# A change to a kernel

A Trainium2 kernel in raw Bass. Each change is traced through the code before it is run; then its result is given, and at the end why.

## The inputs

From the reference program:

~~~python
D_MODEL = 1024
BATCH = 1
SEQ = 256
DEPTH = 1
DEC_BATCH = 1
DEC_SEQ = 1024
PAST_LEN = 512
GRID_W = 64
HEAD_DIM = 128
N_HEADS = D_MODEL // HEAD_DIM
N_KV_HEADS = N_HEADS // 4
Q_BLOCK = 128
ROPE_THETA = 10000.0
ATTN_W = N_HEADS * HEAD_DIM
KV_W = N_KV_HEADS * HEAD_DIM
POOL_WINDOWS = (2, 4, 8, 16)
POOL_GROUPS = len(POOL_WINDOWS)
POOL_W = D_MODEL // 2
POOL_GC = POOL_W // POOL_GROUPS
IN_W = ATTN_W + 2 * KV_W + POOL_W + 2 * D_MODEL
N_EXP_GROUPS = 4
EXP_PER_GROUP = 4
N_EXPERTS = N_EXP_GROUPS * EXP_PER_GROUP
TOP_K = 2
D_EXPERT = 256
EPS = 1e-6
kernel_name = "hybrid_diffusion_prefix_gqa_pool_hiermoe_step"
_drawn_inputs = setup_inputs
def setup_inputs(seed: int = 0) -> dict:
    key = jax.random.key(seed)
    ks = jax.random.split(key, 26)
    f32 = jnp.float32
    nrm = lambda k, shape, s: jax.random.normal(k, shape, f32) * s
    return {
        'x_prompt': nrm(ks[0], (BATCH, SEQ, D_MODEL), 1.0),
        'x_sample': nrm(ks[1], (DEC_BATCH, DEC_SEQ, D_MODEL), 1.0),
        'cache_k': nrm(ks[2], (DEC_BATCH, DEPTH, PAST_LEN, N_KV_HEADS, HEAD_DIM), 1.0),
        'cache_v': nrm(ks[3], (DEC_BATCH, DEPTH, PAST_LEN, N_KV_HEADS, HEAD_DIM), 1.0),
        'c': nrm(ks[4], (DEC_BATCH, D_MODEL), 1.0),
        'c_ctx': nrm(ks[5], (D_MODEL,), 1.0),
        'norm1_g': 1.0 + nrm(ks[6], (DEPTH, D_MODEL), 0.02),
        'norm2_g': 1.0 + nrm(ks[7], (DEPTH, D_MODEL), 0.02),
        'w_ada': nrm(ks[8], (DEPTH, D_MODEL, 6 * D_MODEL), 0.5 * D_MODEL ** -0.5),
        'b_ada': nrm(ks[9], (DEPTH, 6 * D_MODEL), 0.02),
        'w_in': nrm(ks[10], (DEPTH, D_MODEL, IN_W), D_MODEL ** -0.5),
        'q_norm_g': 1.0 + nrm(ks[11], (DEPTH, HEAD_DIM), 0.02),
        'k_norm_g': 1.0 + nrm(ks[12], (DEPTH, HEAD_DIM), 0.02),
        'w_pool': nrm(ks[13], (DEPTH, POOL_GROUPS, POOL_GC, POOL_GC), POOL_GC ** -0.5),
        'pool_scale': 1.0 + nrm(ks[14], (DEPTH, POOL_W), 0.02),
        'w_branch_a': nrm(ks[15], (DEPTH, ATTN_W, D_MODEL), ATTN_W ** -0.5),
        'w_branch_b': nrm(ks[16], (DEPTH, POOL_W, D_MODEL), POOL_W ** -0.5),
        'w_out': nrm(ks[17], (DEPTH, D_MODEL, D_MODEL), D_MODEL ** -0.5),
        'w_router_group': nrm(ks[18], (DEPTH, D_MODEL, N_EXP_GROUPS), D_MODEL ** -0.5),
        'w_router_expert': nrm(ks[19], (DEPTH, D_MODEL, N_EXPERTS), D_MODEL ** -0.5),
        'w_exp_gate': nrm(ks[20], (DEPTH, N_EXPERTS, D_MODEL, D_EXPERT), D_MODEL ** -0.5),
        'w_exp_up': nrm(ks[21], (DEPTH, N_EXPERTS, D_MODEL, D_EXPERT), D_MODEL ** -0.5),
        'w_exp_down': nrm(ks[22], (DEPTH, N_EXPERTS, D_EXPERT, D_MODEL), D_EXPERT ** -0.5),
        'final_norm_g': 1.0 + nrm(ks[23], (D_MODEL,), 0.02),
    }
def setup_inputs(seed=0):
    import zlib
    import numpy as np
    out = dict(_drawn_inputs(seed))
    spreads = {}
    factors = {'cache_k': 8.0,
     'cache_v': 8.0,
     'norm1_g': 2.887,
     'norm2_g': 5.567,
     'q_norm_g': 8.0,
     'k_norm_g': 3.092,
     'pool_scale': 8.0,
     'final_norm_g': 2.902}
    for name, (base, spread) in spreads.items():
        noise = np.random.default_rng([zlib.crc32(name.encode()), seed]).standard_normal(out[name].shape)
        drawn = base * np.exp(spread * noise) if base else spread * noise
        out[name] = __import__('jax').numpy.asarray(drawn.astype(out[name].dtype))
    for name, factor in factors.items():
        out[name] = (out[name] * factor).astype(out[name].dtype)
    return out
~~~

## The kernel

This version passes the check below. Parts that the changes do not touch are left out, as marked.

~~~python
from collections import namedtuple
from contextlib import ExitStack
import numpy as np
import concourse.bass as bass
from concourse import mybir
ALU = mybir.AluOpType
ACT = mybir.ActivationFunctionType
AX = mybir.AxisListType
F32 = mybir.dt.float32
F32R = mybir.dt.float32r
I32 = mybir.dt.int32
P = 128
D = 1024
CTX, LAT, PAST = 256, 1024, 512
TOK = CTX + LAT
TILES = TOK // P
CTX_TILES = CTX // P
# ... lines 18 to 23 left out
EG, EPG, NE, FE = 4, 4, 16, 256
# ... lines 25 to 36 left out
HOME, T = 2, 80
FILLS = -(-TOK // T)
HOMES = HOME * NE
WHOLE = float(3 << 22)
SPARE = max(min(k * -(-(TOK - HOME * T) // T), (2 * TOK - (HOME * T - T + 1) * k) // T) for k in range(1, NE + 1))
SLOTS = HOMES + SPARE
# ... lines 43 to 46 left out
    def step(self, ins):
        ins.then_inc(self.sem, 1)
        self.n += 1
        self.eng.wait_ge(self.sem, self.extra + self.n)
# ... lines 51 to 55 left out
def build(nc, io, last_block=99):
    with ExitStack() as ctx:
        base = (nc.sbuf_base + 31) // 32 * 32
        def at(name, shape, dt, off):
            return nc.alloc_sbuf_tensor_at(name, shape, dt, offset=base + off)
# ... lines 61 to 65 left out
        KB = 1024
        RA, RHL, RKV, RW, RS, RC = 0, 40 * KB, 120 * KB, 176 * KB, 200 * KB, 205 * KB
        psum = ctx.enter_context(nc.psum_tensor("psum", [P, 4096], F32))
# ... lines 69 to 172 left out
        with nc.Block() as block:
            @block.sync
            def _(sp):
# ... lines 176 to 191 left out
                def load_w(n):
                    sp.wait_ge(s["w_lo1"], n)
                    sp.dma_start(w_raw[:], io["w_in"][bass.ds(n, 1)].rearrange("o p k n -> p (o k) n")).then_inc(s["w_in0"], 16)
                def load_ada(n, j):
# ... lines 196 to 199 left out
                    sp.dma_start(adaT[j][:], io["w_adaT"][bass.ds(2 * n + j - 8, 1)].rearrange("o p m k -> p (o m) k")).then_inc(s[f"ada_in{j}"], 16)
# ... lines 201 to 216 left out
                def store_gate(i, j):
                    sp.wait_ge(s[f"gate_r{j}"], i + 1)
                    sp.dma_start(io["gates"][bass.ds(2 * i + j, 1)].rearrange("o p n -> p (o n)"), gst[j][:]).then_inc(s[f"gate_st{j}"], 16)
# ... lines 220 to 598 left out
            def _(pool):
                def split(n, j):
                    pool.wait_ge(s[f"w_hi{j}"], n + 1)
                    nc.gpsimd.tensor_tensor(w_lo[j][:], w_raw[:, :, j * P:(j + 1) * P], w_hi[j][:], ALU.subtract).then_inc(s[f"w_lo{j}"], 1)
# ... lines 603 to 617 left out
                def k_low(j):
                    pool.wait_ge(s["k_hi"], j + 1)
                    nc.gpsimd.tensor_tensor(kT_lo[:, j, 0:TOK], kraw[j][:], kT_hi[:, j, 0:TOK], ALU.subtract).then_inc(s["k_lo"], 1)
# ... lines 621 to 628 left out
                def short_split(z):
# ... lines 630 to 637 left out
                    nc.gpsimd.tensor_tensor(sq_lo[:], q, sq_hi[:], ALU.subtract).then_inc(s["s_q"], 1)
                for z in range(SHORTS + 1):
                    short_split(z)
                    if z == 0:
                        pool.wait_ge(s["cache_hi"], 1)
                        nc.gpsimd.tensor_tensor(kT_lo[:, :, TOK:KEYS], kc_raw[:], kT_hi[:, :, TOK:KEYS], ALU.subtract).then_inc(s["cache_lo"], 1)
            @block.vector
            def _(dve):
# ... lines 646 to 691 left out
                def low(k):
                    dve.wait_ge(s["h_hi_r"], k + 1)
                    nc.vector.tensor_tensor(h_lo[:, k, :], h_full[:, k, :], h_hi[:, k, :], ALU.subtract).then_inc(s["h_lo_r"], 1)
                def first_split(j):
                    dve.wait_ge(s[f"w_hi{j}"], 1)
                    nc.vector.tensor_tensor(w_lo[j][:], w_raw[:, :, j * P:(j + 1) * P], w_hi[j][:], ALU.subtract).then_inc(s[f"w_lo{j}"], 1)
# ... lines 698 to 833 left out
                def short_norm(z):
                    dve.wait_ge(s["s_exped"], GRP * (z + 1))
                    own.step(nc.vector.reciprocal(short_inv[:], short_sum[:]))
                    nc.vector.tensor_tensor(sprob[:], sprob[:], short_inv[:].unsqueeze(2).broadcast_to([P, GRP, CTX]), ALU.mult).then_inc(s["s_normed"], 1)
# ... lines 838 to 887 left out
        gt2_row = [at(f"gt2_row{q}", [P, KC, P], F32, RA + (16 + 4 * q) * KB) for q in range(2)]
# ... lines 889 to 938 left out
        def over_units(eng, prologue, step, epilogue, own=None, per=0, merge_weights=lambda: None):
# ... lines 940 to 963 left out
        def routed(name, shape, dt=F32):
# ... lines 965 to 969 left out
        def early_routed(name, shape, dt=F32):
# ... lines 971 to 978 left out
        either = early_routed("either", [P, TILES, NE], F32R)
# ... lines 980 to 983 left out
        hotT = early_routed("hotT", [P, 2, TILES, HOMES], F32R)
        assert e_at[0] <= RHL
        hot_e = [at(f"hot_e{c}", [P, EARLY, T], F32R, RHL + (40 + 8 * c) * KB) for c in range(2)]
        full = at("full", [P, TILES, NE], F32, RHL + 51 * KB)
# ... lines 988 to 997 left out
        above = routed("above", [P, 2, TILES, HOMES])
        hotB = routed("hotB", [P, 2 * TILES, T], F32R)
        hotW = routed("hotW", [P, 2 * TILES, 2, HOMES], F32R)
        above_s = at("above_s", [P, 2 * TILES, SPARE], F32, RA)
        hotT_s = at("hotT_s", [P, 2 * TILES, SPARE], F32R, RA + 3 * KB)
        hotW_s = at("hotW_s", [P, 2 * TILES, 2, SPARE], F32R, RA + 6 * KB)
        w_hi_top = routed("w_hi_top", [P, 2 * TILES], F32R)
        w_lo_top = routed("w_lo_top", [P, 2 * TILES])
        id_sum = routed("id_sum", [P, HOMES])
        trash = routed("trash", [P, HOMES])
        assert r_at[0] <= RC
        k_at = [RHL + 56 * KB]
        def kept(name, shape, dt):
            k_at[0] += (4 * int(np.prod(shape[1:])) + 31) // 32 * 32
            return at(name, shape, dt, k_at[0] - (4 * int(np.prod(shape[1:])) + 31) // 32 * 32)
        ids = kept("ids", [P, SLOTS], I32)
        wrow = kept("wrow", [P, SPARE], I32)
        n_spare = kept("n_spare", [P, 1], I32)
        out_ids = kept("out_ids", [P, SLOTS], I32)
        w_slot = kept("w_slot", [P, SLOTS], F32)
        w_top = kept("w_top", [P, 2, TILES], F32)
        chosen = kept("chosen", [P, 2, TILES, NE], F32)
# ... lines 1020 to 1027 stand in the diff
        for n, w in ROUTE_TABLES:
            tabs[n] = route[:, o:o + w]
            o += w
        for n in "g_max e_sum e_dif e_w mask ranks onehot ids_ps weights_ps rows dve_c".split():
            s["r_" + n] = sem("b4_" + n)
        gu_raw = [at(f"gu_raw{q}", [P, 2, KC, 2 * P], F32, RA + 16 * q * KB) for q in range(2)]
        gu_lo = [at(f"gu_lo{q}", [P, 2, KC, 2 * P], F32R, RA + 16 * q * KB) for q in range(2)]
        gu_hi = [at(f"gu_hi{q}", [P, 2, KC, 2 * P], F32R, RKV + 16 * q * KB) for q in range(2)]
        dn_hi = [at(f"dn_hi{q}", [P, 2, D], F32R, RKV + (32 + 8 * q) * KB) for q in range(2)]
        dn_raw = [at(f"dn_raw{q}", [P, 2, D], F32, RKV + (48 + 8 * q) * KB) for q in range(2)]
        dn_lo = [at(f"dn_lo{q}", [P, 2, D], F32R, RKV + (48 + 8 * q) * KB) for q in range(2)]
# ... lines 1039 to 1047 stand in the diff
        hid_lo = [at(f"hid_lo{q}", [P, 2, 2 * T], F32R, (RW + 22 * KB, RS)[q]) for q in range(2)]
        x_s = at("x_s", [P, KC, T], F32, RW + 8 * KB)
        sig_s, hid_s = (at(n, [P, 2, P], F32, RHL + o * KB) for n, o in (("sig_s", 48), ("hid_s", 49)))
        hidT_s = at("hidT_s", [P, 2, T], F32, RHL + 50 * KB)
        x_row = [kept(f"x_row{j}", [P, 1], I32) for j in range(2)]
        y_row = [kept(f"y_row{j}", [P, 1], I32) for j in range(2)]
        w_gu = io["w_gu"].rearrange("(e p) (c k n) -> e p c k n", p=P, k=KC, n=2 * P)
        w_dn = io["w_dn"].rearrange("(e p) (k n) -> e p k n", p=P, n=D)
        XT_PS, GU_PS, HT_PS, Y_PS = 2048, ((0, 512), (1024, 1536)), 1024, 3072
        def at_start(e, r):
            return isinstance(e, int) and e < 2 and r
        def turned_at(o):
            return psum[:, o:o + 1024].rearrange("p (b n) -> p b n", n=512)[:, :, 0:4 * T].rearrange("p b (k t) -> p b k t", t=T)
        x_turned = turned_at(XT_PS)
# ... lines 1062 to 1070 left out
        def over_experts(eng, step, own=None, per=0):
# ... lines 1072 to 1082 left out
        def later(e, n):
            return not isinstance(e, int) or e >= n
        def more(e, n):
            return not isinstance(e, int) or e + n < NE
# ... lines 1087 to 1095 left out
        BY_PE = (0, 1, 2, 3, 4, 6, 8)
        BY_DVE = [t for t in range(TILES) if t not in BY_PE]
        def total(t):
            return psum[:, 1024 * (t % 4):1024 * (t % 4) + D]
# ... lines 1100 to 1103 left out
        with nc.Block() as block:
            @block.sync
            def _(sp):
# ... lines 1107 to 1204 left out
                def load_gu(e, q, c):
                    sp.wait_ge(s["e_gu"], 2 * e + c - 3)
                    sp.dma_start(gu_raw[q][:, c], w_gu[bass.ds(e, 1), :, c].rearrange("o p k n -> p (o k) n")).then_inc(s[f"e_gu_in{q}{c}"], 16)
                def load_dn(e, q):
                    sp.wait_ge(s["e_down"], 2 * e - 2)
                    sp.dma_start(dn_raw[q][:], w_dn[bass.ds(e, 1)].rearrange("o p k n -> p (o k) n")).then_inc(s[f"e_dn_in{q}"], 16)
                def step(e, q):
                    if more(e, 2):
                        load_gu(e + 2, q, 0)
                        load_gu(e + 2, q, 1)
                    if later(e, 1) and more(e, 1):
                        load_dn(e + 1, 1 - q)
# ... lines 1217 to 1221 left out
                for q in range(2):
                    sp.dma_start(gt2_row[q][:], row_of("gt2", q)).then_inc(s["f_rows"], 16)
# ... lines 1224 to 1232 left out
            def _(pool):
                def split(x, w=None):
# ... lines 1235 to 1247 left out
                    nc.gpsimd.tensor_tensor(q_lo[x.par][:], q, q_hi[x.par][:], ALU.subtract).then_inc(s["a_q_lo_r"], 1)
                def step(w, x, n, second=False):
                    if n is not None:
                        split(n, w)
# ... lines 1252 to 1256 left out
                for j in range(2):
                    pool.wait_ge(s["r_rows"], j + 1)
                    pass_wait(pool)
                    nc.gpsimd.indirect_dma_start(xg[j][0:T, :], None, io["h2d"], bass.IndirectOffsetOnAxis(x_row[j][0:T, :], 0)).then_inc(s[f"e_xg{j}"], 16)
                own = Tally(pool, s["e_pool_c"])
                def load_x(e, r):
                    pool.wait_ge(s["e_turned"], 2 * e + r - 1)
                    pass_wait(pool)
                    own.step(nc.gpsimd.tensor_copy(x_row[r][0:T, :], (out_ids if later(e, 2) else ids)[0:T, bass.ds(2 * e + r, 1)]))
                    pass_wait(pool)
                    nc.gpsimd.indirect_dma_start(xg[r][0:T, :], None, io["h2d"], bass.IndirectOffsetOnAxis(x_row[r][0:T, :], 0),
                                                 bounds_check=TOK - 1, oob_is_err=False).then_inc(s[f"e_xg{r}"], 16)
                def add_y(e, r):
                    pool.wait_ge(s["e_y"], 2 * e + r + 1)
                    own.step(nc.gpsimd.tensor_copy(y_row[r][0:T, :], out_ids[0:T, bass.ds(2 * e + r, 1)]))
                    pass_wait(pool)
                    nc.gpsimd.indirect_dma_start(io["y_sum"], bass.IndirectOffsetOnAxis(y_row[r][0:T, :], 0), yst[r][0:T, :], None,
                                                 compute_op=ALU.add).then_inc(s[f"e_y_st{r}"], 16)
                def step(e, q):
                    if more(e, 2):
                        load_x(e + 2, 0)
                        load_x(e + 2, 1)
                    if later(e, 1):
                        add_y(e - 1, 0)
                        add_y(e - 1, 1)
                pool.wait_ge(s["a_fill"], 16 * (TILES + 3))
                pool.wait_ge(s["r_rows"], 4)
# ... lines 1284 to 1292 stand in the diff
                    nc.gpsimd.dma_start(route[:], io["route"]).then_inc(s["o_in"], 16)
                    pool.wait_ge(s["r_rows"], 6)
                    with pool.Fori(0, SPARE) as i:
                        own.enter(i, 3)
                        pass_wait(pool)
                        own.step(nc.gpsimd.tensor_copy(x_row[0][0:T, :], ids[0:T, bass.ds(i + HOMES, 1)]))
                        own.step(nc.gpsimd.tensor_copy(x_row[1][:], wrow[:, bass.ds(i, 1)]))
                        for dst, rows, index in ((xg[0][0:T, :], io["h2d"], x_row[0][0:T, :]),
# ... lines 1301 to 1303 left out
                            nc.gpsimd.indirect_dma_start(dst, None, rows, bass.IndirectOffsetOnAxis(index, 0)).then_inc(s["o_in"], 16)
                        own.step(nc.gpsimd.tensor_copy(y_row[0][0:T, :], out_ids[0:T, bass.ds(i + HOMES, 1)]))
                        pool.wait_ge(s["o_y"], i + 1)
                        pass_wait(pool)
                        nc.gpsimd.indirect_dma_start(io["y_sum"], bass.IndirectOffsetOnAxis(y_row[0][0:T, :], 0), yst[0][0:T, :], None,
# ... lines 1309 to 1315 left out
            def _(pe):
                def head(x, g):
# ... lines 1318 to 1324 left out
                    elif g == 1:
                        pe.wait_ge(s["c_gate1"], 1)
                    elif g:
# ... lines 1328 to 1338 left out
                def values(x, c):
                    b, g = c % 3, c // 3
                    m, last = uses(x, g), c == x.keys // P - 1
# ... lines 1342 to 1378 left out
                def step(w, x, n, second=False):
                    for g in range(GRP):
                        block_(w, g)
                        if g < GRP - 1:
                            head(x, g + 1)
                    if n is not None:
                        head(n, 0)
                    tail(w)
# ... lines 1387 to 1523 left out
                def slot_weights(c):
                    pe.wait_ge(s["r_onehot"], 4)
                    for t in range(TILES):
                        hot = hot_e[c][:, t, :] if t < EARLY else hot_l[:, c, t - EARLY, :]
                        mm = pe.matmul(psum[0:T, WEIGHTS:WEIGHTS + 2 * HOMES], hot, hotW[:, c * TILES + t, :, :].rearrange("p n s -> p (n s)"),
# ... lines 1529 to 1531 left out
                def turn(e, r):
                    pe.wait_ge(s[f"e_xg{r}"], 16 * e + 16)
                    if at_start(e, 1):
                        if e:
                            pe.wait_ge(s["e_x_lo"], r + 1)
                        elif r:
# ... lines 1538 to 1540 left out
                    dst = turned_at(Y_PS if at_start(e, r) else XT_PS)
# ... lines 1542 to 1544 left out
                def gate_up(e, q, c):
# ... lines 1546 to 1548 left out
                    if later(e, 1):
                        pe.wait_ge(s["e_gu_s"], 2 * e + c - 1)
                    elif c == 0:
# ... lines 1552 to 1563 left out
                def down(e, q, r):
                    pe.wait_ge(s["e_dn_hi"], e + 1)
                    pe.wait_ge(s["e_dn_lo"], e + 1)
                    pe.wait_ge(s["e_hid_hi"], 2 * e + 2)
                    pe.wait_ge(s["e_hid_lo"], 2 * e + 2)
                    o = Y_PS if more(e, 1) else (Y_PS, 0)[r]
                    if later(e, 1) and o:
                        pe.wait_ge(s["e_y"], 2 * e + r)
                    elif r and o:
                        pe.wait_ge(s["e_y"], 1)
                    for n, (x, w) in enumerate(((hid_hi, dn_hi), (hid_hi, dn_lo), (hid_lo, dn_hi))):
                        for h in range(2):
                            for c in range(2):
                                mm = pe.matmul(psum[0:T, o + 512 * h:o + 512 * (h + 1)], x[q][:, c, r * T:(r + 1) * T], w[q][:, c, 512 * h:512 * (h + 1)],
                                               start=(n == 0 and c == 0), stop=(n == 2 and c == 1))
                    mm.then_inc(s["e_down"], 1)
                def step(e, q):
                    if later(e, 2) and more(e, 1):
                        turn(e + 1, 0)
                    gate_up(e, q, 0)
                    if not later(e, 2):
                        turn(e + 1, 0)
                    if later(e, 1):
                        down(e - 1, 1 - q, 0)
                    if more(e, 1):
                        turn(e + 1, 1)
                    gate_up(e, q, 1)
                    if later(e, 1):
                        down(e - 1, 1 - q, 1)
# ... lines 1593 to 1596 left out
                over_experts(pe, step)
                down(NE - 1, 1, 0)
# ... lines 1599 to 1605 stand in the diff
                        mm = pe.matmul(psum[0:T, WEIGHTS:WEIGHTS + 2 * SPARE], hotB[:, c, :], hotW_s[:, c, :, :].rearrange("p n s -> p (n s)"),
                                       start=(c == 0), stop=(c == 2 * TILES - 1))
                    mm.then_inc(s["r_ids_ps"], 1)
                    with pe.Fori(0, SPARE) as i:
# ... lines 1610 to 1623 left out
                        for h in range(2):
                            for c in range(2):
                                mm = pe.matmul(psum[0:T, Y_PS + 512 * h:Y_PS + 512 * (h + 1)], hidT_s[:, c, :], dn_raw[0][:, c, 512 * h:512 * (h + 1)],
# ... lines 1627 to 1629 left out
                def residual(t):
                    if t >= 4:
                        pe.wait_ge(s["f_normed"], t - 3)
                    if t in BY_DVE:
# ... lines 1634 to 1643 stand in the diff
                    pe.wait_ge(s["f_gated"], t + 1)
                    for h in (0, 512):
                        mm = pe.matmul(total(t)[:, h:h + 512], ident[:], y[t][:, h:h + 512], start=False, stop=True)
                    mm.then_inc(s["f_sum"], 1)
# ... lines 1648 to 1667 stand in the diff
            def _(act):
                def head(x, g):
# ... lines 1670 to 1687 left out
                def step(w, x, n, second=False):
                    for g in range(GRP):
                        high(w, 3 * g + 1)
                        high(w, 3 * g + 2)
                        if g < GRP - 1:
                            high(w, 3 * g + 3)
                            head(x, g + 1)
                        if second:
                            v_high(1, g)
                    row(w)
                    if n is not None:
                        head(n, 0)
                    high(x, 0)
# ... lines 1701 to 1782 left out
                def x_high(e, q, r):
                    act.wait_ge(s["e_turned"], 2 * e + r + 1)
                    if later(e, 2):
                        act.wait_ge(s["e_gu"], 2 * e - 2)
                    nc.scalar.copy(xT[q][:, :, r * T:(r + 1) * T].rearrange("p (b k) t -> p b k t", b=2),
                                   turned_at(Y_PS if at_start(e, r) else XT_PS)).then_inc(s["e_x_hi"], 1)
# ... lines 1789 to 1794 left out
                def from_low(e, c):
                    act.wait_ge(s["e_gu"], 2 * e + c + 1)
                    if later(e, 1):
                        act.wait_ge(s["e_gu_s"], 2 * e + c - 1)
                    nc.scalar.copy(gu_x[c][:], products(c)[:, :, 2 * T:4 * T]).then_inc(s["e_gu_x"], 1)
                def sigmoid(e, c):
                    act.wait_ge(s["e_gu_s"], 2 * e + c + 1)
                    if later(e, 1):
                        act.wait_ge(s["e_hid"], 2 * e + c - 1)
                    nc.scalar.activation(sig[c][:], gu_s[c][:, 0, :], ACT.Sigmoid).then_inc(s["e_sig"], 1)
                def hidden_high(e, q, c):
                    act.wait_ge(s["e_hid"], 2 * e + c + 1)
                    if later(e, 2):
                        act.wait_ge(s["e_down"], 2 * e - 2)
                    nc.scalar.copy(hid_hi[q][:, c, :], hid[c][:]).then_inc(s["e_hid_hi"], 1)
                def y_out(e, r):
                    act.wait_ge(s["e_down"], 2 * e + r + 1)
                    if later(e, 1):
                        act.wait_ge(s[f"e_y_st{r}"], 16 * e)
                    nc.scalar.mul(yst[r][0:T, :], psum[0:T, Y_PS:Y_PS + D], w_slot[0:T, bass.ds(2 * e + r, 1)]).then_inc(s["e_y"], 1)
                def step(e, q):
                    if later(e, 1) and more(e, 1):
                        x_high(e + 1, 1 - q, 0)
                    if more(e, 1):
                        gu_high(e + 1, 1 - q, 0)
                    from_low(e, 0)
                    if not later(e, 1):
                        x_high(1, 1, 0)
                        x_high(1, 1, 1)
                    sigmoid(e, 0)
                    hidden_high(e, q, 0)
                    if later(e, 1):
                        y_out(e - 1, 0)
                        if more(e, 1):
                            x_high(e + 1, 1 - q, 1)
                    if more(e, 1):
                        gu_high(e + 1, 1 - q, 1)
                    dn_high(e, q)
                    from_low(e, 1)
                    sigmoid(e, 1)
                    hidden_high(e, q, 1)
                    if later(e, 1):
                        y_out(e - 1, 1)
# ... lines 1838 to 1843 stand in the diff
                        act.wait_ge(s["o_turned"], i + 1)
                        nc.scalar.copy(x_s[:].rearrange("p (b k) t -> p b k t", b=2), x_turned).then_inc(s["o_xT"], 1)
# ... lines 1846 to 1850 left out
                        nc.scalar.mul(yst[0][0:T, :], psum[0:T, Y_PS:Y_PS + D], w_slot[0:T, bass.ds(i + HOMES, 1)]).then_inc(s["o_y"], 1)
# ... lines 1852 to 1855 left out
                for t in range(TILES):
                    act.wait_ge(s["f_sum"], t + 1)
                    nc.scalar.activation(junk[t % 2][:], total(t), ACT.Square, accum_out=ssq[:, t:t + 1]).then_inc(s["f_sq"], 1)
# ... lines 1859 to 1862 left out
            def _(dve):
# ... lines 1864 to 1875 left out
                def low(x, c):
                    b, g = c % 3, c // 3
                    dve.wait_ge(s[f"a_t_hi{b}"], uses(x, g) + 1)
                    nc.vector.tensor_tensor(pT_lo[b][g % 2][:], psum[:, TP + 512 * b:TP + 512 * b + 512], pT_hi[b][g % 2][:],
                                            ALU.subtract).then_inc(s[f"a_t_lo{b}"], 1)
# ... lines 1881 to 1890 left out
                def v_low(kv, g):
                    v = split_rows(kv, g)
                    dve.wait_ge(s["a_v_hi"], GRP * kv + g + 1)
                    nc.vector.tensor_tensor(v_lo[v], vals[v], v_hi[v], ALU.subtract).then_inc(s["a_v_lo"], 1)
                def step(w, x, n, second=False):
                    for g in range(GRP):
                        low(w, 3 * g + 1)
                        if g < GRP - 1:
                            head(x, g + 1)
                        elif n is not None:
                            head(n, 0)
                        low(w, 3 * g + 2)
                        if g < GRP - 1:
                            low(w, 3 * g + 3)
                        if second:
                            v_low(1, g)
                    inverse_sums(x)
                    out(w)
                    low(x, 0)
# ... lines 1910 to 1918 left out
                def pool_low(k):
                    dve.wait_ge(s["m_pl_hi"], k + 1)
                    nc.vector.tensor_tensor(pool_lo[:, k, :], pool_raw[k][:], pool_hi[:, k, :], ALU.subtract).then_inc(s["m_pl_lo"], 1)
# ... lines 1922 to 1929 left out
                def merge_weights():
                    for q in range(2):
                        dve.wait_ge(s["m_b_hi"], q + 1)
                        nc.vector.tensor_tensor(wb_lo[q][:], wb_raw[q][:], wb_hi[q][:], ALU.subtract).then_inc(s["m_b_lo"], 1)
# ... lines 1934 to 1942 left out
                def h_low(c):
                    dve.wait_ge(s["m_at_hi"], c + 1)
                    tt(h_lo[:, c, :], qT[:, c, :], h_hi[:, c, :], ALU.subtract).then_inc(s["m_at_lo"], 1)
                def b_low(n):
                    dve.wait_ge(s["m_b_hi"], n + 1)
                    tt(wb_lo[n % 4][:], wb_raw[n % 4][:], wb_hi[n % 4][:], ALU.subtract).then_inc(s["m_b_lo"], 1)
                def a_low(n):
                    dve.wait_ge(s["m_a_hi"], n + 1)
                    tt(wa_lo[n % 2][:], wa_raw[n % 2][:], wa_hi[n % 2][:], ALU.subtract).then_inc(s["m_a_lo"], 1)
# ... lines 1952 to 1964 left out
                def wo_low(k):
                    dve.wait_ge(s["m_wo_hi"], k + 1)
                    tt(wo_lo[k][:], wo_raw[k][:], wo_hi[k][:], ALU.subtract).then_inc(s["m_wo_lo"], 1)
# ... lines 1968 to 1981 left out
                def low(t, n, ks=slice(0, KC)):
                    dve.wait_ge(s["m_mh"], n)
                    tt(ml[t % 2][:, ks, :], merged[:, ks, t * P:(t + 1) * P], mh[t % 2][:, ks, :], ALU.subtract).then_inc(s["m_ml"], 1)
# ... lines 1985 to 2111 left out
                own.step(nc.vector.tensor_copy(id_sum[0:T, :], psum[0:T, IDS:IDS + HOMES]))
                dve.sem_inc(s["r_rows"], 1)
                def split_weights():
                    own.step(nc.vector.tensor_copy(w_hi_top[:], w_top[:].rearrange("p c t -> p (c t)")))
                    own.step(tt(w_lo_top[:], w_top[:].rearrange("p c t -> p (c t)"), w_hi_top[:], ALU.subtract))
                split_weights()
                for c in range(2):
                    own.step(tt(halves(above[:])[:, c, :, 1, :], chosen[:, c], full[:], ALU.mult))
                    own.step(tt(halves(above[:])[:, c, :, 0, :], chosen[:, c], halves(above[:])[:, c, :, 1, :], ALU.subtract))
                ab = [P, 2 * TILES, HOMES]
                above_ = above[:].rearrange("p c t n -> p (c t) n")
                own.step(tt(hotW[:, :, 0, :], above_, w_hi_top[:].unsqueeze(2).broadcast_to(ab), ALU.mult))
                tt(hotW[:, :, 1, :], above_, w_lo_top[:].unsqueeze(2).broadcast_to(ab), ALU.mult).then_inc(s["r_onehot"], 1)
                own.step(ts(ids[0:T, 0:HOMES], id_sum[0:T, :], -1.0, 0.0, ALU.add, ALU.max))
# ... lines 2126 to 2130 left out
                own.step(nc.vector.scalar_tensor_tensor(trash[0:T, :], id_sum[0:T, :], 0.0, tabs["trash"][0:T, 0:HOMES], ALU.is_equal, ALU.mult))
                own.step(nc.vector.scalar_tensor_tensor(out_ids[0:T, 0:HOMES], id_sum[0:T, :], -1.0, trash[0:T, :], ALU.add, ALU.add))
                def slot_table():
                    own.step(tt(fills[:], count[:].unsqueeze(2).broadcast_to([P, NE, FILLS]),
                                tabs["tile0"].unsqueeze(1).broadcast_to([P, NE, FILLS]), ALU.is_gt))
                    own.step(nc.vector.reduce_sum(n_tiles[:], fills[:], AX.X))
                    own.step(tt(sums[:], tabs["upto"].rearrange("p (e f) -> p e f", f=NE), n_tiles[:].unsqueeze(1).broadcast_to([P, NE, NE]), ALU.mult))
# ... lines 2138 to 2140 left out
                    own.step(nc.vector.tensor_copy(w_slot[0:T, 0:HOMES], psum[0:T, WEIGHTS:WEIGHTS + HOMES]))
                    own.step(tt(w_slot[0:T, 0:HOMES], w_slot[0:T, 0:HOMES], psum[0:T, WEIGHTS + HOMES:WEIGHTS + 2 * HOMES], ALU.add))
                    dve.sem_inc(s["r_rows"], 1)
# ... lines 2144 to 2163 stand in the diff
                    dve.wait_ge(s["e_x_hi"], 2 * e + r + 1)
                    hi, lo = (xT[q][:, :, (r + d) * T:(r + d + 1) * T].rearrange("p (b k) t -> p b k t", b=2) for d in (0, 2))
                    tt(lo, turned_at(Y_PS if at_start(e, r) else XT_PS), hi, ALU.subtract).then_inc(s["e_x_lo"], 1)
                def gu_low(e, q, c):
                    dve.wait_ge(s["e_gu_hi"], 2 * e + c + 1)
                    tt(gu_lo[q][:, c], gu_raw[q][:, c], gu_hi[q][:, c], ALU.subtract).then_inc(s["e_gu_lo"], 1)
                def dn_low(e, q):
                    dve.wait_ge(s["e_dn_hi"], e + 1)
                    tt(dn_lo[q][:], dn_raw[q][:], dn_hi[q][:], ALU.subtract).then_inc(s["e_dn_lo"], 1)
                def hidden(e, c):
                    dve.wait_ge(s["e_gu_x"], 2 * e + c + 1)
                    if later(e, 1):
# ... lines 2176 to 2181 left out
                    if later(e, 1):
                        dve.wait_ge(s["e_hid_lo"], 2 * e + c - 1)
                    tt(hid[c][:], gu_s[c][:, 1, :], sig[c][:], ALU.mult).then_inc(s["e_hid"], 1)
                def hidden_low(e, q, c):
                    dve.wait_ge(s["e_hid_hi"], 2 * e + c + 1)
                    tt(hid_lo[q][:, c, :], hid[c][:], hid_hi[q][:, c, :], ALU.subtract).then_inc(s["e_hid_lo"], 1)
                def step(e, q):
                    if later(e, 1) and more(e, 1):
                        x_low(e + 1, 1 - q, 0)
                    if more(e, 1):
                        gu_low(e + 1, 1 - q, 0)
                    if not later(e, 1):
                        x_low(1, 1, 0)
                        x_low(1, 1, 1)
                    hidden(e, 0)
                    hidden_low(e, q, 0)
                    if later(e, 1) and more(e, 1):
                        x_low(e + 1, 1 - q, 1)
                    if more(e, 1):
                        gu_low(e + 1, 1 - q, 1)
                    else:
                        dn_low(e, q)
                    hidden(e, 1)
                    hidden_low(e, q, 1)
                    if more(e, 1):
                        dn_low(e, q)
# ... lines 2208 to 2210 left out
                slot_table()
                gu_low(0, 0, 1)
# ... lines 2213 to 2220 stand in the diff
                    own.step(tt(starts[:], ends[:], n_tiles[:], ALU.subtract))
                    own.step(ts(starts[:], starts[:], float(HOMES - HOME), None, ALU.add))
# ... lines 2223 to 2225 left out
                    for c in range(2):
                        own.step(tt(by_pick[:, c], chosen[:, c], starts[:].unsqueeze(1).broadcast_to(te), ALU.mult))
# ... lines 2228 to 2237 left out
                    own.step(tt(above_s[:], begin.unsqueeze(2).broadcast_to(sb), tabs["slot"][:, HOMES:SLOTS].unsqueeze(1).broadcast_to(sb), ALU.is_equal))
                    w_flat = w_top[:].rearrange("p c t -> p (c t)")
                    own.step(nc.vector.tensor_copy(w_hi_top[:], w_flat))
                    own.step(tt(w_lo_top[:], w_flat, w_hi_top[:], ALU.subtract))
                    for c in range(2):
                        h = slice(c * TILES, (c + 1) * TILES)
                        own.step(tt(hotT_s[:, h, :], above_s[:, h, :], tabs["token"].unsqueeze(2).broadcast_to([P, TILES, SPARE]), ALU.mult))
                        own.step(tt(hotB[:, h, :], posB[:, h].unsqueeze(2).broadcast_to(bb), col, ALU.is_equal))
                    own.step(tt(hotW_s[:, :, 0, :], above_s[:], w_hi_top[:].unsqueeze(2).broadcast_to(sb), ALU.mult))
                    own.step(tt(hotW_s[:, :, 1, :], above_s[:], w_lo_top[:].unsqueeze(2).broadcast_to(sb), ALU.mult))
                    dve.sem_inc(s["r_onehot"], 1)
                    own.step(tt(past[:], tabs["slot"][:, 0:SPARE].unsqueeze(2).broadcast_to([P, SPARE, NE]),
                                ends[:].unsqueeze(1).broadcast_to([P, SPARE, NE]), ALU.is_ge))
# ... lines 2251 to 2256 left out
                    own.step(ts(ids[0:T, HOMES:SLOTS], id_sum[0:T, 0:SPARE], -1.0, 0.0, ALU.add, ALU.max))
                    own.step(nc.vector.scalar_tensor_tensor(trash[0:T, 0:SPARE], id_sum[0:T, 0:SPARE], 0.0, tabs["trash"][0:T, HOMES:SLOTS], ALU.is_equal, ALU.mult))
                    own.step(nc.vector.scalar_tensor_tensor(out_ids[0:T, HOMES:SLOTS], id_sum[0:T, 0:SPARE], -1.0, trash[0:T, 0:SPARE], ALU.add, ALU.add))
                    own.step(nc.vector.tensor_copy(w_slot[0:T, HOMES:SLOTS], psum[0:T, WEIGHTS:WEIGHTS + SPARE]))
                    own.step(tt(w_slot[0:T, HOMES:SLOTS], w_slot[0:T, HOMES:SLOTS], psum[0:T, WEIGHTS + SPARE:WEIGHTS + 2 * SPARE], ALU.add))
# ... lines 2262 to 2270 left out
                tt, ts = nc.vector.tensor_tensor, nc.vector.tensor_scalar
                def gate(t):
                    dve.wait_ge(landed[t], Y_IN[t])
                    tt(y[t][:], y[t][:], gt2_row[int(t >= CTX_TILES)][:].rearrange("p k n -> p (k n)"), ALU.mult).then_inc(s["f_gated"], 1)
                def join(t):
                    dve.wait_ge(s["f_gated"], t + 1)
                    tt(x1[:, t, :], x1[:, t, :], y[t][:], ALU.add).then_inc(s["f_summed"], 1)
                def finish(t):
                    r, a, b = rstd[:, t:t + 2], nsq[:, t:t + 2], ntmp[:, t:t + 2]
                    dve.wait_ge(s["f_sq"], t + 2)
                    own.step(ts(a, ssq[:, t:t + 2], 1.0 / D, EPS, ALU.mult, ALU.add))
# ... lines 2282 to 2286 left out
                    for u in (t, t + 1):
                        nc.vector.scalar_tensor_tensor(x1[:, u, :], total(u), rstd[:, u:u + 1], final_g[:], ALU.mult, ALU.mult).then_inc(s["f_normed"], 1)
                dve.wait_ge(s["f_rows"], 32)
                for t in range(0, TILES, 2):
                    gate(t)
                    gate(t + 1)
                    for u in (t, t + 1):
                        if u in BY_DVE:
# ... lines 2295 to 2305 left out
def route_tables():
    p, rep = np.arange(P), lambda v: np.broadcast_to(np.asarray(v).reshape(1, -1), (P, np.size(v)))
    tabs = {
# ... lines 2309 to 2315 left out
        "col": rep(p), "row": p[:, None], "trash": TOK + 1 + p[:, None] + P * np.where(np.arange(SLOTS) == HOMES - 1, 2, np.arange(SLOTS) % 2)[None, :],
# ... lines 2317 to 2335 left out
def layouts(a):
# ... lines 2337 to 2339 left out
    cols = lambda v: v.reshape(-1, P).T
# ... lines 2341 to 2372 left out
    for name, shape in (("y", (TOK, D)), ("out_k", (KV, HD, CTX)), ("out_v", (KV, HD, CTX))):
        io[name] = nc.dram_tensor(name, shape, f32, kind="ExternalOutput").ap()
    for name, shape in (("gates", (2 * KC, P, TOK)), ("poolT", (4, P, TOK)), ("rows", (14 * KC, P)), ("csd", (2, D)), ("h2d", (TOK, D)), ("y_sum", (TOK + 3 * P, D))):
# ... lines 2376 to 2380 left out
~~~

## The check

Each version is built for the chip and then run in the instruction-level simulator with its race detector on. The run must end, and the outputs must be finite and agree with the reference within bounds. A version can fail by a data race, a semaphore race, a deadlock, NaN or inf, wrong values, a read of memory that it has not written, or a refusal by the build. The simulator fills memory that was never written with NaN and refuses most reads of bytes that still belong to an earlier tile. The race detector takes semaphore waits and drains, with what follows from them, as order. Queue order serves between TensorE's matmuls and transposes, except in the row-tile case below; on another engine it does not order a compute instruction's write after an earlier compute instruction's read, whatever the distance. It also counts as data races, when nothing orders them, two engines on one PSUM bank and 32-partition quadrant, reads included; two matmuls from different row tiles of one tiling mode into one bank and quadrant; and two Pool instructions in which different Q7 cores both read or both write the same 16 partitions, the cores being counted from each operand's start partition. A wait on an engine's compute instruction covers its earlier compute instructions. Most reads of SBUF or PSUM bytes last written under another tensor's name are refused, padding included.

## Change 1, to the kernel above

~~~diff
--- before.py
+++ after.py
@@ -1020,8 +1020,8 @@
         ranks = kept("ranks", [P, TILES, NE], F32)
         n_tiles, ends = (kept(n, [P, NE], F32) for n in ("n_tiles", "ends"))
         cols = kept("cols", [P, P], F32)
-        tile_at, last_row = kept("tile_at", [P, TILES], F32), kept("last_row", [P, 2], F32)
-        last_at = kept("last_at", [P, 2, TILES], F32)
+        tile_at, last_row = kept("tile_at", [P, TILES], F32), kept("last_row", [P, 1], F32)
+        last_at = kept("last_at", [P, TILES], F32)
         assert k_at[0] <= RHL + 60 * KB
         o = 0
         tabs = {}
@@ -1039,9 +1039,8 @@
         xg = [at(f"xg{j}", [P, D], F32, RA + (32 + 4 * j) * KB) for j in range(2)]
         xT = [at(f"xT{q}", [P, KC, 4 * T], F32R, (RW + 8 * KB, RHL + 60 * KB)[q]) for q in range(2)]
         yst = [at(f"yst{j}", [P, D], F32, RHL + (40 + 4 * j) * KB) for j in range(2)]
-        hot_last = [at(f"hot_last{r}", [P, TILES, P], F32, RHL + (60 + 5 * r) * KB) for r in range(2)]
-        y_last = [[at(f"y_last{r}{q}", [P, D], F32, o) for q, o in enumerate(os)]
-                  for r, os in enumerate(((RW + 12 * KB, RW + 16 * KB), (RA + 28 * KB, RHL + 70 * KB)))]
+        hot_last = at("hot_last", [P, TILES, P], F32, RHL + 60 * KB)
+        y_last = [at(f"y_last{q}", [P, D], F32, RW + (12 + 4 * q) * KB) for q in range(2)]
         gu_x, gu_s = ([at(f"{n}{c}", [P, 2, 2 * T], F32, RHL + o * KB + 1728 * c) for c in range(2)] for n, o in (("gu_x", 74), ("gu_s", 48)))
         sig, hid = ([at(f"{n}{c}", [P, 2 * T], F32, RHL + o * KB + 896 * c) for c in range(2)] for n, o in (("sig", 52), ("hid", 54)))
         hid_hi = [at(f"hid_hi{q}", [P, 2, 2 * T], F32R, (RS + 2 * KB, RHL + 78 * KB)[q]) for q in range(2)]
@@ -1284,9 +1283,10 @@
                 load_x(1, 0)
                 load_x(1, 1)
                 over_experts(pool, step, own, 4)
+                add_y(NE - 1, 0)
                 n_left = pool.value_load(n_spare[0:1, 0:1], min_val=0, max_val=SPARE)
-                for r in range(2):
-                    pool.wait_ge(s[f"e_y_st{r}"], 16 * (NE - 1))
+                pool.wait_ge(s["e_y_st0"], 16 * NE)
+                pool.wait_ge(s["e_y_st1"], 16 * (NE - 1))
                 own = Tally(pool, s["o_pool_c"])
                 def body():
                     pool.wait_ge(s["e_down"], 2 * NE)
@@ -1599,7 +1599,7 @@
                 down(NE - 1, 1, 1)
                 def body():
                     pe.wait_ge(s["r_onehot"], 5)
-                    pe.wait_ge(s["e_y"], 2 * NE + 2)
+                    pe.wait_ge(s["e_y"], 2 * NE + 1)
                     for c in range(2 * TILES):
                         mm = pe.matmul(psum[0:T, IDS_S:IDS_S + SPARE], hotB[:, c, :], hotT_s[:, c, :], start=(c == 0), stop=(c == 2 * TILES - 1))
                     for c in range(2 * TILES):
@@ -1634,10 +1634,10 @@
                         pe.wait_ge(s["f_summed"], BY_DVE.index(t) + 1)
                     for h in (0, 512):
                         pe.matmul(total(t)[:, h:h + 512], ident[:], x1[:, t, h:h + 512], start=True, stop=False)
-                def last(t, r):
-                    end = t in BY_DVE and r == 1
+                def last(t):
+                    end = t in BY_DVE
                     for h in (0, 512):
-                        mm = pe.matmul(total(t)[:, h:h + 512], hot_last[r][0:T, t, :], y_last[r][int(t >= CTX_TILES)][0:T, h:h + 512], start=False, stop=end)
+                        mm = pe.matmul(total(t)[:, h:h + 512], hot_last[0:T, t, :], y_last[int(t >= CTX_TILES)][0:T, h:h + 512], start=False, stop=end)
                     if end:
                         mm.then_inc(s["f_sum"], 1)
                 def join(t):
@@ -1648,20 +1648,15 @@
                 pe.wait_ge(s["f_clear"], 1)
                 residual(1)
                 residual(2)
-                pe.wait_ge(s["e_y"], 2 * NE)
-                last(1, 0)
-                last(2, 0)
-                pe.wait_ge(s["e_y"], 2 * NE + 2)
-                for t in (0, 3):
-                    residual(t)
-                    last(t, 0)
+                pe.wait_ge(s["e_y"], 2 * NE + 1)
+                residual(0)
+                residual(3)
                 for t in range(4):
-                    last(t, 1)
+                    last(t)
                 for t in range(TILES):
                     if t >= 4:
                         residual(t)
-                        last(t, 0)
-                        last(t, 1)
+                        last(t)
                     if t in BY_PE:
                         join(t)
             @block.scalar
@@ -1838,6 +1833,7 @@
                 x_high(0, 0, 0)
                 x_high(0, 0, 1)
                 over_experts(act, step)
+                y_out(NE - 1, 0)
                 def body():
                     with act.Fori(0, SPARE) as i:
                         gate = psum[0:T, 0:2 * FE].rearrange("p (c h n) -> p c h n", c=2, h=2)[:, :, 0, :]
@@ -2144,20 +2140,18 @@
                 def last_rows():
                     own.step(nc.vector.tensor_copy(cols[:], tabs["col"]))
                     own.step(ts(tile_at[:], tabs["token"], tabs["row"], -1.0, ALU.subtract, ALU.add))
-                    own.step(nc.vector.tensor_copy(last_row[0:T, :], out_ids[0:T, HOMES - 2:HOMES]))
-                    own.step(tt(last_at[0:T], last_row[0:T].unsqueeze(2).broadcast_to([T, 2, TILES]),
-                                tile_at[0:T].unsqueeze(1).broadcast_to([T, 2, TILES]), ALU.subtract))
+                    own.step(nc.vector.tensor_copy(last_row[0:T, :], out_ids[0:T, HOMES - 1:HOMES]))
+                    own.step(tt(last_at[0:T], last_row[0:T].broadcast_to([T, TILES]), tile_at[0:T], ALU.subtract))
                 def to_tokens():
                     shape = [T, TILES, P]
                     dve.wait_ge(s["e_gu"], 2 * NE)
-                    for r in range(2):
-                        own.step(tt(hot_last[r][0:T], cols[0:T].unsqueeze(1).broadcast_to(shape), last_at[0:T, r].unsqueeze(2).broadcast_to(shape), ALU.is_equal))
-                def last_out(r):
-                    n, o = 2 * (NE - 1) + r, (Y_PS, 0)[r]
+                    own.step(tt(hot_last[0:T], cols[0:T].unsqueeze(1).broadcast_to(shape), last_at[0:T].unsqueeze(2).broadcast_to(shape), ALU.is_equal))
+                def last_out():
+                    n = 2 * NE - 1
                     dve.wait_ge(s["f_rows"], 32)
                     dve.wait_ge(s["e_down"], n + 1)
                     for q in range(2):
-                        nc.vector.scalar_tensor_tensor(y_last[r][q][0:T, :], psum[0:T, o:o + D], w_slot[0:T, n:n + 1],
+                        nc.vector.scalar_tensor_tensor(y_last[q][0:T, :], psum[0:T, 0:D], w_slot[0:T, n:n + 1],
                                                        gt2_row[q][0:T].rearrange("p k n -> p (k n)"), ALU.mult, ALU.mult).then_inc(s["e_y"], 1)
                 tt = nc.vector.tensor_tensor
                 def x_low(e, q, r):
@@ -2213,8 +2207,7 @@
                 last_rows()
                 over_experts(dve, step)
                 to_tokens()
-                last_out(0)
-                last_out(1)
+                last_out()
                 def body():
                     dve.wait_ge(s["e_down"], 2 * NE)
                     dve.wait_ge(s["o_in"], 16)
~~~

### Trace

1. The hunks, in order.
- `last_row` shrinks to [P,1] and `last_at` to [P,TILES], both in the kept area.
- `hot_last` becomes one tile at RHL+60 KB. `y_last` becomes two tiles at RW+12 KB and RW+16 KB.
- Pool gains `add_y(NE - 1, 0)` and then waits for `e_y_st0` at 16*NE instead of 16*(NE-1). It touches `yst[0]`, `y_row[0]` and `y_sum`.
- The PE spare body waits for `e_y` at 2*NE+1 = 33 instead of 34.
- PE `last` loses its `r` argument.
- The PE ending now waits once, for 33, and runs `last` once per tile.
- ScalarE gains `y_out(NE - 1, 0)` after its loop. It reads PSUM banks 6 and 7, writes `yst[0]` and increments `e_y`.
- VectorE's `last_rows`, `to_tokens` and `last_out` keep only slot 31. `last_out` reads PSUM banks 0 and 1 and increments `e_y` twice.
- VectorE calls `last_out()` once.

2. Space and shapes. The kept area only shrinks, so its assert holds. `hot_last` takes 10*128*4 = 5120 bytes, RHL+60 to RHL+65 KB, which is where `hot_last[0]` stood. `y_last` keeps the old slot-0 addresses. The dropped tiles at RHL+65, RA+28 and RHL+70 KB free space. No new overlap arises from these tiles.

3. Operand legality on VectorE. `last_row[0:T].broadcast_to([T, TILES])` repeats a [80,1] operand along the free dimension. `tile_at[0:T]` is [80,10] and the output `last_at[0:T]` is [80,10]. In `to_tokens` the three shapes are [80,10,128]. `last_out` takes one tensor input from PSUM, `psum[0:T, 0:D]`, together with one from SBUF, so the PSUM page's limit of one PSUM tensor input is respected. The new names are written before they are read: `out_ids` feeds `last_row`, then `last_at`, then `hot_last`, each through `own.step`.

4. Values. Slot 30 now goes through `y_sum`, scaled by `w_slot[0:T, 30]`. Slot 31 stays on the one-hot route with `w_slot[0:T, 31:32]`. Column 31 of `out_ids` feeds `last_row`, which agrees. An empty row of slot 30 goes to a trash row of `y_sum`: (slot % 2) is 0, so the row is TOK + p or near it, inside TOK + 3*P. No contribution is lost or doubled on the intended schedule.

5. PE counts on `e_y`. ScalarE gives 30 increments for experts 0 to 14, then one for `y_out(15,0)`. VectorE gives two in `last_out`. The total is 33 = 2*NE+1. A wait for 33 needs every increment, so the PE waits are sound. `residual(3)` overwrites columns 3072 to 4096, which `y_out(15,0)` reads; it follows the wait for 33. `residual(0)` overwrites columns 0 to 1024, which `last_out` reads; it follows too.

6. Does `y_out(15,0)` see finished data and a free `yst[0]`? It waits for `e_down` at 31, the increment of `down(15,1,0)`, and for `e_y_st0` at 16*15 = 240, the store of `add_y(14,0)`. Both happen without anything from this instruction, so there is no cycle. `down(15,1,0)` waits for `e_y` at 30. Before that count only ScalarE has added, because `last_out` needs `e_down` at 32, which comes later on PE. The first 30 are therefore unambiguous, and so is `add_y(14,1)`, whose wait is for 30.

7. Pool's new wait: `pool.wait_ge(s["e_y"], 2 * e + r + 1)` with e = 15, r = 0 is a wait for 31. Which increment brings `e_y` from 30 to 31? One candidate is `y_out(15,0)`, which is the one intended. The others are the two from `last_out`. Are those held behind `y_out(15,0)`?
- `last_out` waits for `f_rows` at 32 and `e_down` at n+1 = 32.
- `e_down` reaches 32 with `down(15,1,1)`. There `o = Y_PS if more(e, 1) else (Y_PS, 0)[r]` gives o = 0, so both `if later(e, 1) and o` and `elif r and o` are false. PE takes no `e_y` wait.
- The other waits of that `down`, on `e_dn_hi`, `e_dn_lo`, `e_hid_hi` and `e_hid_lo`, concern work before `y_out(15,0)` on ScalarE. `hidden_high` is in the loop, while the new `y_out` comes after it.
- `to_tokens` waits for `e_gu` at 32, again earlier work.
Nothing printed on VectorE's path to `last_out` depends on `y_out(15,0)`, which may itself be held up by `e_y_st0`.

8. A possible schedule with numbers. `e_y` = 30. PE finishes `down(15,1,0)` (`e_down` 31) and `down(15,1,1)` (`e_down` 32). ScalarE is still waiting for the store of slot 28, or still copying. VectorE's first `scalar_tensor_tensor` completes and `e_y` = 31. Pool passes, rewrites `y_row[0]`, and issues the accumulate DMA from `yst[0]` while ScalarE has not written slot 30 there. The wait for 31 can be met by increments of different engines. It is a semaphore race, and the unordered `yst[0]` access is its consequence.

9. Did the earlier version have this? There both post-30 steps were VectorE's own, and the waits for 32 and 34 saw increments of one engine in issue order. ScalarE and VectorE were never concurrent contributors. The new version mixes them for the first time.

10. Remaining places. Pool's `e_y_st0` wait at 16*NE is met by 16 completions, with the last from `add_y(15,0)`, so there is no deadlock. How the sync engine orders its reads of `y_sum` after that extra add is in left-out lines, and so are the tenants of `yst[0]`'s bytes in the ending; nothing is concluded from those. `add_y(15,0)` adds one `own.step` after those of the expert steps; `own` is replaced afterwards, so its count is not carried on.

11. Weighing. Shapes, space, values and the PE counts hold. The fault is the wait for `e_y` at 31 in `add_y(NE - 1, 0)`, which either `y_out(15,0)` on ScalarE or `last_out` on VectorE can satisfy. In simulated time ScalarE probably comes first, so wrong values are less likely than a report from the detector. That report could be worded as a data race on `yst[0]`, but the ambiguous wait itself is met first. The forecast is a semaphore race.

Verdict before the run: it fails with a semaphore race (chance of passing: 6 in 100).

### Result

The version failed with a semaphore race.

~~~text
SemaphoreRace: DVE (I-11121) increments semaphore 225:b5_y from 31 to 32 and is not ordered after Pool (I-4012)'s wait for it >= 31, which can be met by Activation (I-9195) (incremented it to 31) and also by this update: on hardware the wait may pass after either.
~~~

## Trying a fix

Steps 7 and 8 found it: Pool (I-4012) is `add_y(NE - 1, 0)` waiting for 31, Activation (I-9195) is `y_out(NE - 1, 0)`, and DVE (I-11121) is `last_out`'s first increment, 31 to 32. VectorE must wait for ScalarE's increment before adding its own.

~~~diff
--- before.py
+++ after.py
@@ -2149,4 +2149,5 @@
                 def last_out():
                     n = 2 * NE - 1
+                    dve.wait_ge(s["e_y"], n)
                     dve.wait_ge(s["f_rows"], 32)
                     dve.wait_ge(s["e_down"], n + 1)
~~~

VectorE now waits for 31, which only `y_out(NE - 1, 0)` can bring, so both its increments follow everything Pool's wait counted. No cycle arises: that `y_out` needs `e_down` at 31 and `e_y_st0` at 240, neither from `last_out`. The total stays 33. The remaining risk is an unprinted wait of the sync engine that does not cover the added store into `y_sum`, or another user of `yst[0]`. A pass is the likelier outcome. Chance of passing: 77 in 100.

The patched version passed the check.

The run confirms that the wait for 31 orders both `last_out` increments, and no second fault appeared; the patched version was not run on a chip. The patch cures the fault. It gives up an overlap: both VectorE multiplies, not just their increments, now wait for `y_out(NE - 1, 0)`. "VectorE must wait" is too strong: a semaphore of their own for the increments of `last_out`, with PE's waits changed to match, would also separate them.

## Why change 1 failed

The rule behind the message: an increment that could also meet a wait must be ordered after that wait, or after the increments that the wait counted.

Before the change, Pool's last printed wait on `e_y` was that of `add_y(14, 1)`, for 30. VectorE's increments followed those 30, because `last_out` waited on `e_down` for a count that came only after PE's own wait for 30 in `down`.

A chip could be harmed (not run): engines meet only through semaphores, as the Trainium skill's architecture page says, so Pool could send `yst[0]` to `y_sum` before ScalarE has written it.

The trace in hindsight. Steps 7 and 8 decided it, with the right wait, the right value and the right two engines. The counts in steps 5 and 6 hold. The message settles step 11's doubt about what is reported first: Activation did reach 31 first in the run, and the ambiguous wait was named, with no data race on `yst[0]`. Step 10 left the readers of `y_sum` and the ending's tenants of `yst[0]` to lines left out; the patched version passed with both unchanged, so the check found no fault there. Step 7 goes too far in naming both increments of `last_out` as ones that could bring `e_y` from 30 to 31: the second follows the first on VectorE, so only the first could. Step 7 does not follow `f_rows` to its source: its two printed increments, of 16 each, are the sync engine's loads of `gt2_row`, and the lines just before them, with any wait they hold, are left out. The trace named no second fault, and the run of the patched version showed none.

To carry over. When more than one engine increments a semaphore, as when a step moves to another engine, check for each wait that every increment it does not count is ordered after the wait, or after the increments that it counts.
